# A change to a kernel

A Trainium2 kernel in raw Bass. Each change is traced through the code before it is run; then its result is given, and at the end why.

## The inputs

From the reference program:

~~~python
D_MODEL = 1024
BATCH = 1
SEQ = 512
DEPTH = 1
DEC_BATCH = 1
DEC_SEQ = 1024
PAST_LEN = 128
HEAD_DIM = 64
N_Q_A = 8
N_KV_A = 2
GROUP_A = N_Q_A // N_KV_A
N_HEADS_B = 8
WIDTH_A = N_Q_A * HEAD_DIM
WIDTH_B = N_HEADS_B * HEAD_DIM
MIX_WIDTH = WIDTH_A + WIDTH_B
KV_WIDTH_A = N_KV_A * HEAD_DIM
IN_PROJ_WIDTH = WIDTH_A + 2 * KV_WIDTH_A + 3 * WIDTH_B
Q_BLOCK = 128
GRID_W = 64
ROPE_AXIS_DIM = HEAD_DIM // 2
ROPE_THETA = 10000.0
NA_KH = 8
NA_KW = 16
D_FF = 2816
CONV_W = 3
PLE_DIM = 256
EPS = 1e-6
kernel_name = "hymba_gqa_natten_convffn_ple_encoder"
_drawn_inputs = setup_inputs
def setup_inputs(seed: int = 0) -> dict:
    key = jax.random.key(seed)
    ks = jax.random.split(key, 24)
    f32 = jnp.float32
    def nrm(k, shape, scale):
        return jax.random.normal(k, shape, f32) * scale
    def gain(k, shape):
        return 1.0 + 0.05 * jax.random.normal(k, shape, f32)
    return {
        "x_prompt": nrm(ks[0], (BATCH, SEQ, D_MODEL), 1.0),
        "x_sample": nrm(ks[1], (DEC_BATCH, DEC_SEQ, D_MODEL), 1.0),
        "p_prompt": nrm(ks[2], (DEPTH, BATCH, SEQ, PLE_DIM), 1.0),
        "p_sample": nrm(ks[3], (DEPTH, DEC_BATCH, DEC_SEQ, PLE_DIM), 1.0),
        "attn_norm": gain(ks[4], (DEPTH, D_MODEL)),
        "w_in": nrm(ks[5], (DEPTH, D_MODEL, IN_PROJ_WIDTH), D_MODEL ** -0.5),
        "q_norm_a": gain(ks[6], (DEPTH, HEAD_DIM)),
        "k_norm_a": gain(ks[7], (DEPTH, HEAD_DIM)),
        "rpb_b": nrm(ks[8], (DEPTH, N_HEADS_B, 2 * NA_KH - 1, 2 * NA_KW - 1), 0.1),
        "out_norm_a": gain(ks[9], (DEPTH, WIDTH_A)),
        "out_norm_b": gain(ks[10], (DEPTH, WIDTH_B)),
        "w_out": nrm(ks[11], (DEPTH, MIX_WIDTH, D_MODEL), MIX_WIDTH ** -0.5),
        "ffn_norm": gain(ks[12], (DEPTH, D_MODEL)),
        "w_up": nrm(ks[13], (DEPTH, D_MODEL, 2 * D_FF), D_MODEL ** -0.5),
        "conv_w": nrm(ks[14], (DEPTH, CONV_W, 2 * D_FF), CONV_W ** -0.5),
        "conv_b": nrm(ks[15], (DEPTH, 2 * D_FF), 0.02),
        "w_down": nrm(ks[16], (DEPTH, D_FF, D_MODEL), D_FF ** -0.5),
        "ple_norm": gain(ks[17], (DEPTH, D_MODEL)),
        "w_ple_gate": nrm(ks[18], (DEPTH, D_MODEL, D_MODEL), D_MODEL ** -0.5),
        "w_ple": nrm(ks[19], (DEPTH, PLE_DIM, D_MODEL), PLE_DIM ** -0.5),
        "final_norm": gain(ks[20], (D_MODEL,)),
    }
def setup_inputs(seed=0):
    import zlib
    import numpy as np
    out = dict(_drawn_inputs(seed))
    spreads = {}
    factors = {'conv_b': 4.965, 'ple_norm': 21.724}
    for name, (base, spread) in spreads.items():
        noise = np.random.default_rng([zlib.crc32(name.encode()), seed]).standard_normal(out[name].shape)
        drawn = base * np.exp(spread * noise) if base else spread * noise
        out[name] = __import__('jax').numpy.asarray(drawn.astype(out[name].dtype))
    for name, factor in factors.items():
        out[name] = (out[name] * factor).astype(out[name].dtype)
    return out
~~~

## The kernel

This version passes the check below. Parts that the changes do not touch are left out, as marked.

~~~python
from contextlib import ExitStack
import numpy as np
import concourse.bass as bass
from concourse import mybir
F32 = mybir.dt.float32
F32R = mybir.dt.float32r
ALU = mybir.AluOpType
ACT = mybir.ActivationFunctionType
AXX = mybir.AxisListType.X
P = 128
D = 1024
KT = D // P
TP, TS = 512, 1024
T = TP + TS
GT = 512
G = T // GT
DH = 64
NPAIR_A, NPAIR_B = 4, 4
NPAIR = NPAIR_A + NPAIR_B
# ... lines 20 to 23 left out
GRID = 64
NA_KH, NA_KW = 8, 16
RPB_R, RPB_C = 2 * NA_KH - 1, 2 * NA_KW - 1
NEG = 2.0 ** 100
QSCALE = 1.0 / np.sqrt(DH)
N_IN = 18
# ... lines 30 to 36 left out
NA_TILES = 5
ITEMS = 24
def item(m):
    s, n = divmod(m, 12)
    g, t = divmod(n, 4)
    return s, g, t, 3 * s + g
NA_ROWS, NA_COLS, VROWS = 8, 16, 4
NA_WIDE = P // VROWS
NA_LEFT = [min(max(NA_COLS * t - NA_KW // 2, 0), GRID - NA_WIDE) for t in range(GRID // NA_COLS)]
BLOCK_KEYS = VROWS * GRID
VBLOCKS = T // BLOCK_KEYS
KEY_BLOCKS = [(0, 2), (2, 3), (3, 3)]
TAB_BLOCK0 = [1, 1, 0]
TAB_ROWS, TAB_COLS = 4 * VROWS, NA_WIDE + NA_COLS
RPB_PADDED = (NA_ROWS + TAB_ROWS - 1, NA_COLS + TAB_COLS - 1)
def table_col(t):
    return NA_LEFT[t] - NA_COLS * t + NA_COLS
def window(kind, m):
    _, g, t, _ = item(m)
    if kind == "A":
        return (0, TP) if g == 0 else (TP, TS)
    block, n = KEY_BLOCKS[g]
# ... lines 59 to 67 stand in the diff
        def sem(name):
            return ctx.enter_context(nc.semaphore(name))
        base = ((nc.sbuf_base + 31) // 32) * 32
        KB = 1024
        class Region:
            def __init__(self, at):
                self.at = at
            def __call__(self, name, shape, dt=F32):
                h = nc.alloc_sbuf_tensor_at(name, [P] + list(shape), dt, offset=self.at)
                self.at += ((int(np.prod(shape)) * 4 + 31) // 32) * 32
# ... lines 78 to 88 left out
        rsum = c("rsum", [ITEMS])
        nmax = c("nmax", [ITEMS])
        rinv = c("rinv", [2, 4])
        ident = c("ident", [P])
        squares0 = c.at
# ... lines 94 to 96 left out
        gate_t = nc.alloc_sbuf_tensor_at("gate_t", [P, GT], F32, offset=squares0)
        assert c.at <= squares0 + 2 * KB, (c.at, squares0)
        B0 = squares0 + 2 * KB
# ... lines 100 to 105 left out
        H0 = c.at
        H = c("H", [KT, T])
        X0 = c.at
        END = nc.sbuf_usable_end
        def over(name, t, shape, dt=F32R, plus=0):
            return nc.alloc_sbuf_tensor_at(name, [P] + list(shape), dt, offset=t + plus)
        c = Region(H0)
        rstd = c("rstd", [T])
        slots = [c.at, c.at + 6 * KB]
# ... lines 115 to 117 left out
        late = c.at
# ... lines 119 to 121 left out
        oq, oql, oqh = over("oq", late, [T], F32), over("oql", late, [T]), over("oqh", late, [T], F32R, 6 * KB)
        qsq = over("qsq", late, [2, GT], F32, 12 * KB)
        mask_in, mask_r = over("mask_in", late, [T], F32, 16 * KB), over("mask_r", late, [T], F32R, 16 * KB)
        assert c.at == X0
# ... lines 126 to 131 left out
        obh = c("obh", [T], F32R)
        qs = c("qs", [G, GT])
        accx = c("accx", [2, GT])
        assert c.at <= END
        c = Region(late)
        QA0, KHA0, KLA0 = (c(name, [T]) for name in ("QA0", "KHA0", "KLA0"))
        c = Region(B0)
# ... lines 139 to 151 stand in the diff
        TR = c("TR", [TAB_ROWS, TAB_COLS])
        assert c.at <= H0 - 24 * KB, (c.at, H0)
        c = Region(X0)
        vraw = c("vraw", [T])
        acc_o = [c("acc_a", [T]), c("acc_b", [T])]
        sqo = c("sqo", [GT])
# ... lines 158 to 164 stand in the diff
        c = Region(X0 + 18 * KB)
        to = c("to", [2, 2, GT])
        sqh = c("sqh", [2, GT])
        assert c.at <= END
        c = Region(X0 + 6 * KB)
        u = c("u", [T])
# ... lines 171 to 174 left out
        assert c.at <= END, (c.at, END)
        c = Region(X0 + 6 * KB)
        acc_h = c("acc_h", [T])
        acc_g = nc.alloc_sbuf_tensor_at("acc_g", [P, 2, GT], F32, offset=X0 + 6 * KB)
        sqe = [gate_t, nc.alloc_sbuf_tensor_at("sqe", [P, GT], F32, offset=X0 + 10 * KB)]
        PH0 = nc.alloc_sbuf_tensor_at("PH0", [P, T], F32R, offset=X0 + 12 * KB)
        PL0 = nc.alloc_sbuf_tensor_at("PL0", [P, T], F32R, offset=X0 + 18 * KB)
        PH1 = nc.alloc_sbuf_tensor_at("PH1", [P, T], F32R, offset=X0 + 24 * KB)
        PL1 = nc.alloc_sbuf_tensor_at("PL1", [P, T], F32R, offset=X0 + 30 * KB)
        PH, PL = [PH0, PH1], [PL0, PL1]
        ps = ctx.enter_context(nc.psum_tensor("ps", [P, 8, GT], F32))
        def flat(t):
            return t.rearrange("p a b -> p (a b)")
# ... lines 188 to 190 left out
        def cols(g, n=GT):
            return slice(g * n, (g + 1) * n)
        c_ld = sem("c_ld")
        w_ld = [sem("w_ld0"), sem("w_ld1")]
        w_sc = sem("w_sc")
        w_hi = sem("w_hi")
        w_lo = sem("w_lo")
        w_done = sem("w_done")
        stage_end = [sem("stage_end")]
        stored = sem("stored")
# ... lines 201 to 203 left out
        def load_weight(sp, n, slot, wait=True):
            if wait:
                at_least(sp, w_lo, n - 1)
            src = a["w"][bass.ds(n, 1)].rearrange("a p n -> p (a n)")
            nc.sync.dma_start(raw[:, slot, :], src).then_inc(w_ld[slot], 16)
# ... lines 209 to 228 left out
        def three_pass(out, wh, wl, xh, xl, first, last):
            nc.tensor.matmul(out, wh, xh, start=first, stop=False)
            nc.tensor.matmul(out, wh, xl, start=False, stop=False)
            return nc.tensor.matmul(out, wl, xh, start=False, stop=last)
        def project(out, slot, g, ks=range(KT), first=True, last=True):
            for k in ks:
                mm = three_pass(out, WH[:, slot, cols(k, P)], WL[:, slot, cols(k, P)],
                                NH[:, k, cols(g)], NL[:, k, cols(g)], first and k == ks[0], last and k == ks[-1])
            return mm
        st_mm, st_std, st_r, st_bc, st_ok = (sem(f"st_{x}") for x in ("mm", "std", "r", "bc", "ok"))
# ... lines 239 to 251 left out
        def rms_spread(pe, call, b, number, bank, free=None):
# ... lines 253 to 255 left out
            for j in range(4):
                col = tok_r[:, 4 * b + j:4 * b + j + 1].to_broadcast([P, P])
                mm = nc.tensor.transpose(ps[:, bank, cols(j, P)], col, ident[:, :])
            mm.then_inc(st_bc, 1)
        def rms_row(act, number, bank, dst):
            act.wait_ge(st_bc, number)
            nc.scalar.activation(dst, ps[:, bank, :], ACT.Copy).then_inc(st_ok, 1)
        x_ld = [sem(f"x_ld{k}") for k in range(KT)]
        x_sq, x_acc, x_hi, x_lo = (sem(f"x_{x}") for x in ("sq", "acc", "hi", "lo"))
        p_rdy = sem("p_rdy")
        a_ev, b_ev = sem("a_ev"), sem("b_ev")
        q_sq, q_mean, q_std, q_rec, q_n, q_rot, q_part, q_fin = (
            sem(f"q_{x}") for x in ("sq", "mean", "std", "rec", "n", "rot", "part", "fin"))
        st_a, st_b, st_h = sem("st_a"), sem("st_b"), sem("st_h")
        a_hi, b_hi, h_hi, a_lo, b_lo, h_lo = (sem(x) for x in ("a_hi", "b_hi", "h_hi", "a_lo", "b_lo", "h_lo"))
        t_ldc = sem("t_ldc")
        BODIES = N_IN // 2
        PART = {(i, slot): "vqk"[(row - NA_TILES) % 3]
                for i in range(BODIES) for slot, row in ((0, 2 * i), (1, NA_TILES + i if i < NA_TILES else 2 * i + 1))
                if slot or i >= NA_TILES}
        ROW = {(i, slot): (2 * i + slot if i >= NA_TILES else NA_TILES + i) for i, slot in PART}
        HALF_EV, HALF_HI, HALF_LO, HALF_ST = (a_ev, b_ev), (a_hi, b_hi), (a_lo, b_lo), (st_a, st_b)
        def splits_before(i, slot):
            return sum(PART[x] != "v" for x in PART if x[1] == slot and x[0] < i)
        def stores_before(i, slot):
            return sum(16 if PART[x] == "v" else 32 for x in PART if x[1] == slot and x[0] < i)
        g_ld, begun, k_hi, k_lo, mk_ld, mk_hi, mk_st = (sem(x) for x in ("g_ld", "begun", "k_hi", "k_lo", "mk_ld", "mk_hi", "mk_st"))
        SMALL = [("eps", eps), ("ones_d", ones_d), ("ident", ident)]
# ... lines 284 to 294 left out
        def plain_view(t):
            return t[:] if len(t.shape) == 2 else flat(t[:])
# ... lines 297 to 302 left out
        def s1_sync(sp):
# ... lines 304 to 316 left out
            def store_plain(i, slot):
                row = ROW[i, slot]
                if PART[i, slot] == "v":
                    sp.wait_ge(HALF_EV[slot], 3 * (i + 1))
                    nc.sync.dma_start(a["qkv"][row], (ob if slot else oa)[:]).then_inc(HALF_ST[slot], 16)
                else:
                    sp.wait_ge(HALF_LO[slot], 3 * splits_before(i + 1, slot))
                    nc.sync.dma_start(a["qkh"][row], (obh if slot else oah)[:].bitcast(F32)).then_inc(HALF_ST[slot], 16)
                    nc.sync.dma_start(a["qkl"][row], (obl if slot else oal)[:].bitcast(F32)).then_inc(HALF_ST[slot], 16)
# ... lines 326 to 330 left out
            for i in range(1, BODIES):
# ... lines 332 to 346 left out
                if i == NA_TILES + 1:
                    sp.wait_ge(mk_st, 16)
                    sp.wait_ge(st_h, 32 * NA_TILES)
                    sp.wait_ge(q_mean, 3 * NA_TILES)
                    sp.wait_ge(q_fin, 3 * NA_TILES)
                    sp.wait_ge(x_lo, KT * G)
# ... lines 353 to 360 stand in the diff
            pool.sem_inc(w_sc, 2)
            for g in range(G):
                for k in range(1, KT):
                    pool.wait_ge(x_sq, KT * g + k + 1)
                    if k == 1:
                        if g > 1:
# ... lines 367 to 453 left out
        def s1_scalar(act):
            nc.scalar.dma_start(flat(gains[:]), a["gains"]).then_inc(g_ld, 16)
# ... lines 456 to 488 left out
            def row(g):
# ... lines 490 to 544 left out
        def s1_vector(dve):
# ... lines 546 to 561 left out
            def head_norm(i, g):
# ... lines 563 to 566 left out
                nc.vector.scalar_tensor_tensor(qn[:, g % 2, :], qs[:, g, :], qk_g[:, bass.ds(i, 1)], qstd[:, g % 2, :],
# ... lines 568 to 593 left out
            def out_plain(i, g, slot):
# ... lines 595 to 598 left out
                dst = (ob if slot else oa)[:, cols(g)]
                r = rstd[:, cols(g)]
                if PART[i, slot] == "q":
                    dst = dst.rearrange("p (t r c) -> p r t c", r=NA_ROWS, c=NA_COLS)
                    bank, r = (x.rearrange("p (r t c) -> p r t c", r=NA_ROWS, c=NA_COLS) for x in (bank, r))
                elif ROW[i, slot] > NA_TILES:
                    dst = dst.rearrange("p (b c r) -> p b r c", c=GRID, r=VROWS)
                    bank, r = (x.rearrange("p (b r c) -> p b r c", r=VROWS, c=GRID) for x in (bank, r))
                nc.vector.tensor_tensor(dst, bank, r, ALU.mult).then_inc(HALF_EV[slot], 1)
            def body(i):
                head = i <= NA_TILES
                first = out_plain if i >= NA_TILES else (lambda i, g, _: out_a(i, g))
# ... lines 611 to 613 left out
                first(i, 0, 0)
                if head:
                    head_norm(i - 1, 1)
                first(i, 1, 0)
# ... lines 618 to 620 left out
                first(i, 2, 0)
# ... lines 622 to 650 left out
            dve.wait_ge(st_ok, 2)
            out_a(0, 1)
            out_plain(0, 1, 1)
            dve.wait_ge(st_ok, 3)
            dve.wait_ge(t_ldc, 16 * len(LATER))
            out_a(0, 2)
            out_plain(0, 2, 1)
# ... lines 658 to 664 stand in the diff
        t_rdy, t_free = ([sem(f"{x}{b}") for b in range(2)] for x in ("t_rdy", "t_free"))
        ri_ok, r_rdy, pv_done, o_copy, o_sum, o_done, o_sq, o_acc, v_rdy, v_free = (
            sem(x) for x in ("ri_ok", "r_rdy", "pv_done", "o_copy", "o_sum", "o_done", "o_sq", "o_acc", "v_rdy", "v_free"))
        O_FREE = T_FREE = ACC_FREE_O = V_FREE = 1
        TBANK, PVBANK, RBANK, VBANK = 4, 6, 7, 3
        PVBANK_B = (6, 2)
        QROW = {"A": lambda i: (i, 4, 5), "B": lambda i: (i * 3 + 6, i * 3 + 7, i * 3 + 8)}
        def probs(m, w):
            return PR[:, m % 2, 0:w]
        def score_bank(m, w):
            return flat(ps[:, 2 * (m % 2):2 * (m % 2) + 2, :])[:, 0:w]
# ... lines 676 to 679 left out
            h = len(b) // 2
            return [b[:h] + b[2 * h:], b[h:2 * h]]
        def places(w):
            b0, b1 = split_blocks(w)
            return sorted((kb, kn, n) for n, (kb, kn) in enumerate(b0 + b1))
        def fills(kind, p, name):
# ... lines 686 to 699 stand in the diff
        def piece(name, row, s):
            return a[name][bass.ds(row, 1), cols(s, DH), :].rearrange("a p n -> p (a n)")
        def load_queries(kind, i, s):
            row = QROW[kind](i)[0]
            load_pieces((piece("qkh", row, s), piece("qkl", row, s)), QS[kind][s], q_ld[kind][s])
            if kind == "B":
                nc.sync.dma_start(Q2[s][0:DH, :], piece("qkh", row, s)).then_inc(q_ld["B"][s], 16)
        def load_keys(kind, i, s):
            row = QROW[kind](i)[1]
            load_pieces((piece("qkh", row, s),) * 2, KH[kind][s], k_ld[kind][s])
            load_pieces((piece("qkl", row, s),) * (2 if kind == "A" else 1), KL[kind][s], k_ld[kind][s])
# ... lines 711 to 719 stand in the diff
            return t[:, (m // 2) % 2, n0 * b:n0 * b + n, cols(m % 2, P)]
        def turned_src(b, n):
            return ps[:, TBANK + b, 0:n * P].rearrange("p (a c) -> p a c", c=P)
        def turned_dst_b(m, w):
# ... lines 724 to 731 stand in the diff
            if m % 4 == 1 and m >= 5 and not middle:
# ... lines 733 to 747 stand in the diff
                    step(kind, p, i, m, before, after)
            steps("A", 0, 0, range(LAP), None, "A")
            for kind, p0, n, then in (("A", 0, NPAIR_A, "B"), ("B", NPAIR_A, NPAIR_B, None)):
                with eng.Fori(0, n - 1) as i:
                    steps(kind, i + p0, i, range(LAP, ITEMS), kind, kind)
                    steps(kind, i + (p0 + 1), i + 1, range(LAP), kind, kind)
                steps(kind, p0 + n - 1, n - 1, range(LAP, ITEMS), kind, then)
                if then:
                    steps(then, p0 + n, 0, range(LAP), kind, then)
            step("B", NPAIR, None, 0, "B", None)
            step("B", NPAIR, None, 1, "B", None)
        def s2_sync(sp):
            def load_table(i, s):
                if not isinstance(i, int) or i or s:
                    sp.wait_ge(tab[1 - s], i + s)
                row = RPB_PADDED[1]
                for r in range(NA_ROWS):
                    src = bass.AP(tensor=a["rpb_tensor"], offset=(i * 2 + s) * (RPB_PADDED[0] * row) + row * r,
                                  ap=[[1, NA_COLS], [row, TAB_ROWS], [1, TAB_COLS]])
                    nc.sync.dma_start(TR[cols(r, NA_COLS), :, :], src).then_inc(t_ld[s], 16)
            def scored(p, s):
                sp.wait_ge(s_rdy, p * ITEMS + 12 * (s + 1))
            load_keys("A", 0, 1)
            load_queries("A", 0, 1)
            load_weight(sp, OUT0, 0)
            load_weight(sp, OUT0 + 1, 1)
# ... lines 774 to 782 stand in the diff
            load_masks(0)
            load_table(0, 0)
            with sp.Fori(1, NPAIR_A) as i:
                for s in range(2):
# ... lines 787 to 805 stand in the diff
            for n, (v, value) in enumerate(((neg1[:], -1.0), (acc_o[0][:], 0.0), (acc_o[1][:], 0.0))):
                at_least(pool, zeroed, n)
                nc.gpsimd.memset(v, value).then_inc(zeroed, 1)
            pool.wait_ge(zeroed, 3)
            scale_weight(pool, OUT0, 0, 1, OUT0 + 1)
            scale_weight(pool, OUT0 + 1, 1, 1, OUT0 + 2)
            def table(i, s):
                pool.wait_ge(t_ld[s], (i + 1) * (16 * NA_ROWS))
                if not isinstance(i, int) or i:
                    pool.wait_ge(m_done, i * ITEMS + ((NPAIR_A - 1) * ITEMS + 12 * (s + 1)))
                size = TAB_ROWS * TAB_COLS
                mirrored = bass.AP(tensor=TR, offset=size - 1, ap=[[size, P], [-VROWS * TAB_COLS, TAB_ROWS // VROWS], [-1, TAB_COLS], [-TAB_COLS, VROWS]])
                by_key = TE[s][:].rearrange("p a (b c) -> p a b c", c=VROWS)
                nc.gpsimd.tensor_tensor(by_key, mirrored, neg1[:].unsqueeze(1).unsqueeze(1).to_broadcast([P, TAB_ROWS // VROWS, TAB_COLS, VROWS]),
                                        ALU.mult).then_inc(tab[s], 1)
            def add(half, p, g):
                pool.wait_ge(o_sq, p * G + g + 1)
                pool.wait_ge(o_acc, p * G + g + ACC_FREE_O)
                v = acc_o[half][:, cols(g)]
                nc.gpsimd.tensor_tensor(v, v, sqo[:], ALU.add).then_inc(o_acc, 1)
            with pool.Fori(0, NPAIR_A - 1) as i:
                for g in range(G):
                    add(0, i, g)
            add(0, NPAIR_A - 1, 0)
            table(0, 0)
            add(0, NPAIR_A - 1, 1)
            add(0, NPAIR_A - 1, 2)
            table(0, 1)
            with pool.Fori(0, NPAIR_B - 1) as i:
                add(1, i + NPAIR_A, 0)
                table(i + 1, 0)
                add(1, i + NPAIR_A, 1)
                add(1, i + NPAIR_A, 2)
                table(i + 1, 1)
            for g in range(G):
# ... lines 841 to 847 stand in the diff
                    for j in range(6):
# ... lines 849 to 864 stand in the diff
                block, w = window("B", m)
                if m % 12 == 0:
                    pe.wait_ge(q_ld["B"][s], queries_landed("B", p))
                    pe.wait_ge(k_ld["B"][s], keys_landed("B", p))
                at = g * GT + t * P
                left = NA_LEFT[t] * VROWS
                out = by_block(ps[:, m % 2, 0:w])
                def keys(x):
                    return by_block(x[:].bitcast(F32R), BLOCK_KEYS)[:, block:block + w // P, left:left + P]
                nc.tensor.matmul(out, QS["B"][s][:, at:at + P].bitcast(F32R), keys(KH["B"][s]), start=True, stop=False)
                nc.tensor.matmul(out, Q2[s][:, at:at + P].bitcast(F32R), keys(KL["B"][s]), start=False, stop=True).then_inc(s_rdy, 1)
            def scores(kind, p, m):
                if kind == "B":
# ... lines 878 to 881 left out
                if m % 12 == 0:
                    pe.wait_ge(q_ld[kind][s], queries_landed(kind, p))
                    pe.wait_ge(k_ld[kind][s], keys_landed(kind, p))
# ... lines 885 to 891 left out
            def turn(kind, p, m):
                _, w = window(kind, m)
                pe.wait_ge(e_done, p * ITEMS + m + 1)
                if kind == "B":
                    pe.wait_ge(t_free[m % 2], fills("B", p, ("T", m)) - 1 + T_FREE)
                    for kb, kn in key_blocks(w):
                        mm = nc.tensor.transpose(ps[0:kn, TBANK + m % 2, cols(kb, P)], probs(m, w)[:, kb * P:kb * P + kn], ident[:, :])
                    mm.then_inc(t_rdy[m % 2], 1)
                    return
                for b, blocks in enumerate(split_blocks(w)):
                    pe.wait_ge(t_free[b], fills(kind, p, ("T", m)) - 1 + T_FREE)
                    for j, (kb, kn) in enumerate(blocks):
                        src = probs(m, w)[:, kb * P:kb * P + kn]
                        mm = nc.tensor.transpose(ps[0:kn, TBANK + b, cols(j, P)], src, ident[:, :])
                    mm.then_inc(t_rdy[b], 1)
            def norm_row(kind, p, b):
                pe.wait_ge(ri_ok, p * 6 + b + 1)
                pe.wait_ge(o_done, p * 6 + b + O_FREE)
                if kind == "B":
                    for t in range(4):
                        mm = nc.tensor.matmul(ps[cols(t % 2, DH), RBANK, cols(t // 2, P)], rinv[:, b % 2, t:t + 1].to_broadcast([P, DH]),
                                              ident[:, :], start=True, stop=True)
                    mm.then_inc(r_rdy, 1)
                    return
                for t in range(4):
                    mm = nc.tensor.transpose(ps[:, RBANK, cols(t, P)], rinv[:, b % 2, t:t + 1].to_broadcast([P, P]),
                                             ident[:, :])
                mm.then_inc(r_rdy, 1)
            def weigh(kind, p, b, m, queries):
                s = b // 3
                k0, w = window(kind, m)
                at = (m % 4) * P
                pe.wait_ge(t_free[0], fills(kind, p, ("T", m + queries // P - 1)) + T_FREE)
                pe.wait_ge(t_free[1], fills(kind, p, ("T", m + queries // P - 1)) + T_FREE)
# ... lines 926 to 928 left out
                for kb, kn, n in todo:
                    mm = nc.tensor.matmul(ps[cols(kb % 2, DH), PVBANK, at:at + queries], VA[s][0:kn, k0 // P + kb, :],
                                          PA[0:kn, (m // 2) % 2, n, c0:c0 + queries],
                                          start=kb < 2, stop=kb >= todo[-1][0] - 1)
                return mm
            def weigh_both(p, b, m, before):
# ... lines 935 to 949 stand in the diff
            def weigh_step(kind, p, m, before=None):
                if kind == "A" and m % 2 == 1:
                    mm = weigh(kind, p, (m - 3) // 4, m - 3, 2 * P)
                    if m % 4 == 1:
                        mm.then_inc(pv_done, 1)
                if kind == "B" and m % 2 == 0:
                    mm = weigh_both(p, (m - 2) // 4, m - 2, before)
                    if m % 4 == 0:
                        mm.then_inc(pv_done, 1)
            def step(kind, p, i, m, before, after):
                if i is not None:
                    if m + 2 < ITEMS:
                        pe.wait_ge(e_done if kind == "A" else m_done, p * ITEMS + m + 1)
                        scores(kind, p, m + 2)
                    elif after:
                        pe.wait_ge(e_done if kind == "A" else m_done, p * ITEMS + m + 1)
                        scores(after, p + 1, m + 2 - ITEMS)
                    turn(kind, p, m)
                if m >= 3 or kind == "B" and m == 2:
                    weigh_step(kind, p, m, before)
                elif m < 2 and before:
                    weigh_step(before, p - 1, m + ITEMS)
                if i is not None and m % 4 == 3:
                    norm_row(kind, p, m // 4)
                if i is not None:
                    new_values(kind, p, m, after, values_b)
            scores("A", 0, 0)
            values("A", 0, 0)
            scores("A", 0, 1)
            values("A", 0, 1)
            every_pair(pe, step)
        def s2_scalar(act):
# ... lines 982 to 990 stand in the diff
                act.wait_ge(m_done, p * ITEMS + m + 1)
                src = score_bank(m, w) if kind == "A" else SC[:, m % 2, 0:w]
                nc.scalar.activation(probs(m, w), src, ACT.Exp, bias=nmax[:, m:m + 1], scale=-1.0,
                                     accum_out=rsum[:, m:m + 1]).then_inc(e_done, 1)
            def turned(kind, p, m, b):
                _, w = window(kind, m)
                act.wait_ge(t_rdy[b], fills(kind, p, ("T", m)))
                if kind == "B":
                    nc.scalar.activation(turned_dst_b(m, w), turned_src(b, len(key_blocks(w))), ACT.Copy).then_inc(t_free[b], 1)
                else:
                    src = turned_src(b, len(split_blocks(w)[b]))
                    nc.scalar.activation(turned_dst(PA, m, w, b), src, ACT.Copy).then_inc(t_free[b], 1)
# ... lines 1003 to 1005 left out
            def out_copy(p, b):
                s, g = divmod(b, 3)
                act.wait_ge(pv_done, p * 6 + b + 1)
                act.wait_ge(o_done, p * 6 + b + O_FREE)
                nc.scalar.activation(osum[cols(s, DH), :], ps[DH:P, PVBANK, :], ACT.Copy).then_inc(o_copy, 1)
            def step(kind, p, i, m, before, after):
# ... lines 1012 to 1015 left out
                if kind == "A":
                    turned(kind, p, m, 0)
                    act.wait_ge(t_rdy[1], fills(kind, p, ("T", m)))
                elif m % 2 == 0:
                    turned(kind, p, m, 0)
                else:
                    act.wait_ge(t_rdy[1], fills(kind, p, ("T", m)))
                if m + 2 < ITEMS:
                    exps(kind, p, m + 2)
                elif after:
# ... lines 1026 to 1032 stand in the diff
                    out_copy(*over)
                if m == 3 and before is None:
                    act.wait_ge(all_stored, 1)
                if m == 3 and before:
                    square(p - 1, 2)
                if m == 19:
                    square(p, 0)
                if m == 23:
                    square(p, 1)
            def square(p, g):
                act.wait_ge(o_done, p * 6 + (3 + g + 1 + O_FREE))
                act.wait_ge(o_acc, p * G + g + ACC_FREE_O)
                src = H[:, bass.ds(p, 1), cols(g)].rearrange("p a n -> p (a n)")
                nc.scalar.activation(sqo[:], src, ACT.Square).then_inc(o_sq, 1)
            exps("A", 0, 0)
            values(0, 0)
            exps("A", 0, 1)
            values(0, 1)
            every_pair(act, step)
        def s2_vector(dve):
# ... lines 1053 to 1061 stand in the diff
                if kind == "A":
                    dve.wait_ge(s_rdy, p * ITEMS + m + 1)
                    nc.vector.tensor_reduce(nmax[:, m:m + 1], score_bank(m, w), AXX, ALU.min).then_inc(m_done, 1)
                else:
                    dve.wait_ge(e_done, p * ITEMS + m - 1)
                    dve.wait_ge(s_rdy, p * ITEMS + m + 1)
                    if m % 12 == 0:
                        dve.wait_ge(tab[s], p - NPAIR_A + 1)
                    dve.sem_inc(dve_passed, 1)
                    at = table_col(t) * VROWS
                    bias = TE[s][:, TAB_BLOCK0[g]:TAB_BLOCK0[g] + w // P, at:at + P]
# ... lines 1073 to 1075 left out
            def turned(kind, p, m):
                _, w = window(kind, m)
                dve.wait_ge(t_rdy[1], fills(kind, p, ("T", m)))
                if kind == "B":
# ... lines 1080 to 1082 left out
            def inverse(p, b):
                dve.wait_ge(e_done, p * ITEMS + 4 * b + 4)
                nc.vector.reciprocal(rinv[:, b % 2, :], rsum[:, 4 * b:4 * b + 4]).then_inc(ri_ok, 1)
            def out(kind, p, b):
                s, g = divmod(b, 3)
                rows = cols(s, DH)
                if kind == "B":
                    dve.wait_ge(pv_done, p * 6 + b + 1)
                    dve.wait_ge(o_copy, p * 6 + b + 1)
                    dst = H[rows, bass.ds(p, 1), cols(g)].rearrange("p a n -> p (a n)")
                    dst = dst.rearrange("p (r t c) -> p t r c", r=NA_ROWS, c=NA_COLS)
                    for half, done in enumerate((o_sum, o_done)):
                        v, r = (x.rearrange("p (t r c) -> p t r c", t=2, c=NA_COLS)
                                for x in (ps[cols(half, DH), PVBANK_B[b % 2], 0:2 * P], rspread[cols(half, DH), :]))
                        nc.vector.tensor_tensor(dst[:, half::2], v, r, ALU.mult).then_inc(done, 1)
                    return
                dve.wait_ge(o_copy, p * 6 + b + 1)
                nc.vector.tensor_tensor(osum[rows, :], ps[0:DH, PVBANK, :], osum[rows, :], ALU.add).then_inc(o_sum, 1)
                dve.wait_ge(o_sum, p * 6 + b + 1)
                dve.wait_ge(r_rdy, p * 6 + b + 1)
                dst = H[rows, bass.ds(p, 1), cols(g)].rearrange("p a n -> p (a n)")
                nc.vector.tensor_tensor(dst, osum[rows, :], ps[rows, RBANK, :], ALU.mult).then_inc(o_done, 1)
            def step(kind, p, i, m, before, after):
                own = kind if m > 1 else before
                over = read_out(kind, p, m, before, False)
                if i is not None:
                    if after is None and m in (20, 21):
                        split_lo(dve, OUT0 + m - 20, m - 20)
                    if m + 2 < ITEMS:
                        row_max(kind, p, m + 2)
                    elif after:
                        row_max(after, p + 1, m + 2 - ITEMS)
                    if kind == "A" or m % 2 == 1:
                        turned(kind, p, m)
                if over and own == "B":
                    out("B", *over)
# ... lines 1119 to 1125 stand in the diff
                        ready = read_out(kind, p, m - 1, before, False)
                        if ready and (kind if m > 2 else before) == "A":
                            out("A", *ready)
            row_max("A", 0, 0)
            values(0, 0)
            row_max("A", 0, 1)
            values(0, 1)
            every_pair(dve, step)
        oh_hi, oh_lo, r_free, r_t, r_s, h_up, h_sq, h_acc, acc_zero = (
            sem(x) for x in ("oh_hi", "oh_lo", "r_free", "r_t", "r_s", "h_up", "h_sq", "h_acc", "acc_zero"))
        o_rdy = sem("o_rdy")
        n_hi, n_lo, u_done, c_ok, tap, gl_ok, mul_ok, m_hi, m_lo, d_rdy, h_add = (
            sem(x) for x in ("n_hi", "n_lo", "u_done", "c_ok", "tap", "gl_ok", "mul_ok", "m_hi", "m_lo", "d_rdy", "h_add"))
        e_cen, e_tap, e_gl, e_mul, e_hi, e_lo, e_rdy, e_add, f_sq, f_acc, f_hi, f_lo = (
            sem(x) for x in ("e_cen", "e_tap", "e_gl", "e_mul", "e_hi", "e_lo", "e_rdy", "e_add", "f_sq", "f_acc", "f_hi", "f_lo"))
        p_ld, p_hi, p_lo = sem("p_ld"), sem("p_hi"), sem("p_lo")
        acc_zero3, pl_rdy, gt_rdy, g_t, g_sig, g_mul, g_up, g_sq, g_acc, y_dve, y_pool, y_act, warmed = (
            sem(x) for x in ("acc_zero3", "pl_rdy", "gt_rdy", "g_t", "g_sig", "g_mul", "g_up", "g_sq", "g_acc", "y_dve", "y_pool", "y_act", "warmed"))
# ... lines 1144 to 1165 left out
        def s3_pool(pool):
            pool.sem_inc(h_acc, 1)
            pool.wait_ge(pv_done, NPAIR * 6)
# ... lines 1169 to 1193 left out
        def s3_tensor(pe):
# ... lines 1195 to 1212 left out
            def body(i, first=False):
                for second in range(2):
                    n = i * 2 + (OUT0 + second)
                    if first and second == 0:
# ... lines 1217 to 1228 left out
        def s3_scalar(act):
            act.wait_ge(pv_done, NPAIR * 6)
# ... lines 1231 to 1241 left out
            def squares(i, second):
                for g in range(G):
# ... lines 1244 to 1246 left out
                    src = H[:, bass.ds(i * 2 + second, 1), cols(g)].rearrange("p a n -> p (a n)")
                    nc.scalar.activation(sqh[:, (3 * second + g) % 2, :], src, ACT.Square).then_inc(h_sq, 1)
# ... lines 1249 to 1271 left out
        def s3_vector(dve):
# ... lines 1273 to 1278 left out
            def merge(i, second, g):
# ... lines 1280 to 1282 left out
                for half in range(2):
                    nc.vector.tensor_tensor(to[:, g % 2, half, :], ps[:, 2 * g + half, :],
                                            acc_o[half][:, cols(g)], ALU.mult).then_inc(r_free, 1)
# ... lines 1286 to 1345 left out
        def s4_pool(pool):
            pool.sem_inc(h_add, H_FREE)
            pool.sem_inc(mul_ok, 1)
# ... lines 1349 to 1454 left out
        def s4_scalar(act):
# ... lines 1456 to 1459 left out
            def centre(j, gate):
# ... lines 1461 to 1466 left out
                nc.scalar.activation((cg if gate else ca)[:], u[:], ACT.Identity, bias=convb[:, bass.ds(f, 1)],
                                     scale=convw[:, bass.ds(f, 1), 1:2].rearrange("p a b -> p (a b)")).then_inc(c_ok, 1)
# ... lines 1469 to 1516 left out
        def s4_vector(dve):
            for g in range(G):
                group_recip(dve, CALL4, g)
            def taps(j, gate, n):
                dve.wait_ge(w_done, n + 1)
                at_least(dve, tap, j * 8 + 4 * gate)
                nc.vector.tensor_tensor(u[:], flat(ps[:, 3 * gate:3 * gate + 3, :]), rstd_h[:], ALU.mult).then_inc(u_done, 1)
# ... lines 1524 to 1572 left out
            for x, chunk in enumerate(CHUNKS):
                nc.vector.tensor_tensor(u[:, chunk], flat(ps[:, 3:6, :])[:, chunk], rstd_h[:, chunk], ALU.mult).then_inc(u_done, 1)
# ... lines 1575 to 1626 left out
        def gate_ready(eng, q, x):
# ... lines 1628 to 1630 left out
            else:
                eng.wait_ge(gt_rdy, 4 * q + sum(y[1] < G - 1 for y in UNITS[q][:x + 1]))
# ... lines 1633 to 1635 left out
        def s5_sync(sp):
            for n in range(PLE0 + 2, NW):
                load_weight(sp, n, n % 2)
            for g in range(G):
                for m in range(KT):
                    if m < Y_DVE[g]:
                        sp.wait_ge(y_dve, sum(Y_DVE[:g]) + m + 1)
                    else:
                        sp.wait_ge(y_pool, KT * g - sum(Y_DVE[:g]) + m - Y_DVE[g] + 1)
                    nc.sync.dma_start(a["yT"][cols(m, P), cols(g)], H[:, m, cols(g)]).then_inc(stored, 16)
            sp.wait_ge(stored, 16 * KT * G)
        def s5_pool(pool):
# ... lines 1648 to 1652 left out
            for g in range(1, G):
                pool.wait_ge(st_ok, ROW6 + g + 1)
                pool.wait_ge(y_act, KT * (g + 1) - sum(Y_DVE[:g + 1]))
# ... lines 1656 to 1658 left out
        def s5_tensor(pe):
# ... lines 1660 to 1694 left out
            for q in range(NQ):
                if q:
                    pe.wait_ge(w_lo, PLE0 + 3 * q + 1)
                    for c in range(6):
                        pe.wait_ge(g_mul, 6 * (q - 1) + UNITS[q - 1].index(divmod(c, G)) + 1)
# ... lines 1700 to 1825 left out
        block = ctx.enter_context(nc.Block())
# ... lines 1827 to 1866 left out
def shape_constants():
# ... lines 1868 to 1873 left out
    first = k[k % 32 < 16]
# ... lines 1875 to 1935 left out
def program(nc, arrays):
# ... lines 1937 to 1942 left out
    a["qkv"] = nc.dram_tensor("qkv", (N_IN, P, T), F32, kind="Internal").ap()
# ... lines 1944 to 1958 left out
~~~

## The check

Each version is built for the chip and then run in the instruction-level simulator with its race detector on. The run must end, and the outputs must be finite and agree with the reference within bounds. A version can fail by a data race, a semaphore race, a deadlock, NaN or inf, wrong values, a read of memory that it has not written, or a refusal by the build. The simulator fills memory that was never written with NaN and refuses most reads of bytes that still belong to an earlier tile.

## Change 1, to the kernel above

~~~diff
--- before.py
+++ after.py
@@ -59,9 +59,7 @@
     return block, n * P
 def key_blocks(width):
     return [(k, min(P, width - P * k)) for k in range(-(-width // P))]
-V1_AT = 7
-V0_AT = ITEMS - 1
-VFILLS = 3
+V_FIRST = ITEMS - 1
 def build(nc, a):
     ctx = ExitStack()
     with ctx:
@@ -139,13 +137,13 @@
         QB0, Q1, KHB0, KH1, KLB0, KL1 = (c(name, [T]) for name in ("QB0", "Q1", "KHB0", "KH1", "KLB0", "KL1"))
         QS, KH, KL = ({"A": [x, y], "B": [z, y]} for x, y, z in ((QA0, Q1, QB0), (KHA0, KH1, KHB0), (KLA0, KL1, KLB0)))
         value_home = c.at
-        VA = [nc.alloc_sbuf_tensor_at(f"VA{s}", [P, T // P, DH], F32, offset=value_home + 6 * KB * s) for s in range(2)]
+        VA = [nc.alloc_sbuf_tensor_at(f"VA{s}", [P, T // P, DH], F32, offset=value_home + 3 * KB * s) for s in range(2)]
         c = Region(value_home + 12 * KB)
         probs_home = c.at
         PA = c("PA", [2, TS // P, 2 * P])
-        VF = [nc.alloc_sbuf_tensor_at(f"VF{s}", [P, len(NA_LEFT) * VBLOCKS, DH], F32, offset=value_home + 6 * KB * s) for s in range(2)]
         PF = nc.alloc_sbuf_tensor_at("PF", [P, 2, 3, 2 * P], F32, offset=probs_home)
         lows_home = c.at
+        VF = c("VF", [VBLOCKS, len(NA_LEFT), P])
         c = Region(lows_home + 16 * KB)
         PR = c("PR", [2, TS])
         SC = c("SC", [2, 3 * P])
@@ -158,7 +156,7 @@
         osum = c("osum", [GT])
         TE = [c(f"TE{s}", [TAB_ROWS // VROWS, TAB_COLS * VROWS]) for s in range(2)]
         rspread = c("rspread", [2 * P])
-        Q2 = [c("Q2_0", [T]), nc.alloc_sbuf_tensor_at("Q2_1", [P, T], F32, offset=lows_home)]
+        Q2 = [c("Q2_0", [T]), nc.alloc_sbuf_tensor_at("Q2_1", [P, T], F32, offset=value_home + 6 * KB)]
         assert c.at <= END, (c.at, END)
         c = Region(X0)
         rstd_h = c("rstd_h", [T])
@@ -353,8 +351,7 @@
                     sp.wait_ge(x_acc, (KT - 1) * G)
                     load_queries("A", 0, 0)
                     load_keys("A", 0, 0)
-                    for s in range(2):
-                        load_values("A", 0, s)
+                    load_values("A", 0)
             sp.wait_ge(t_ldc, 16 * len(LATER))
         def s1_pool(pool):
             nc.gpsimd.memset(warm[:], 0.0).then_inc(begun, 1)
@@ -658,7 +655,8 @@
             for i in range(1, BODIES):
                 body(i)
         t_ld, tab = ([sem(f"{x}{s}") for s in range(2)] for x in ("t_ld", "tab"))
-        q_ld, k_ld, v_ld = ({kind: [sem(f"{x}{kind}{s}") for s in range(2)] for kind in "AB"} for x in ("q_ld", "k_ld", "v_ld"))
+        q_ld, k_ld = ({kind: [sem(f"{x}{kind}{s}") for s in range(2)] for kind in "AB"} for x in ("q_ld", "k_ld"))
+        v_ld = {kind: sem(f"v_ld{kind}") for kind in "AB"}
         all_stored = sem("all_stored")
         zeroed, pe_passed, dve_passed = sem("zeroed"), sem("pe_passed"), sem("dve_passed")
         s_rdy, m_done, e_done = sem("s_rdy"), sem("m_done"), sem("e_done")
@@ -686,14 +684,12 @@
             if kind == "A":
                 return name[1] + 1 if name[0] == "V" else p * ITEMS + (name[1] + 3)
             return (p - NPAIR_A) * (ITEMS // 2) + (NPAIR_A * ITEMS + 2 + name[1] // 2 + 1)
-        def value_fills(p, s, k):
-            return (p - NPAIR_A) * (2 * VFILLS) + (VFILLS * s + k)
+        def value_fills(p, block):
+            return (p - NPAIR_A) * VBLOCKS + block
         def keys_landed(kind, p):
             return 64 if kind == "A" else (p - NPAIR_A) * 48 + 64
         def queries_landed(kind, p):
             return p * 32 + 32 if kind == "A" else (p - NPAIR_A) * 48 + 64
-        def values_landed(kind, p):
-            return 16 if kind == "A" else (p - NPAIR_A) * 16 + 16
         def load_pieces(src, dst, done):
             for half, x in enumerate(src):
                 nc.sync.dma_start(dst[cols(half, DH), :], x).then_inc(done, 16)
@@ -711,9 +707,9 @@
         def load_masks(s):
             nc.sync.dma_start(Q2[s][DH:P, :], a["na_mask"][0:DH]).then_inc(q_ld["B"][s], 16)
             nc.sync.dma_start(KL["B"][s][DH:P, :], a["na_mask"][DH:P]).then_inc(k_ld["B"][s], 16)
-        def load_values(kind, i, s):
+        def load_values(kind, i):
             row = QROW[kind](i)[2]
-            nc.sync.dma_start(vraw[cols(s, DH), :], piece("qkv", row, s)).then_inc(v_ld[kind][s], 16)
+            nc.sync.dma_start(vraw[:], a["qkv"][bass.ds(row, 1)].rearrange("a p n -> p (a n)")).then_inc(v_ld[kind], 16)
         def turned_dst(t, m, w, b):
             n0 = len(split_blocks(w)[0])
             n = len(split_blocks(w)[b])
@@ -724,8 +720,8 @@
             return PF[:, (m // 2) % 2, 0:len(key_blocks(w)), cols(m % 2, P)]
         def value_src(b):
             return ps[:, TBANK + b, 0:6 * DH].rearrange("p (a c) -> p a c", c=DH)
-        def value_part(s, k):
-            return VF[s][:, 8 * k:8 * k + 8, :], ps[:, VBANK, :].rearrange("p (a c) -> p a c", c=DH)
+        def value_part(block):
+            return flat(VF[:, block, :, :]), ps[:, VBANK, :]
         def read_out(kind, p, m, before, middle):
             if m == 1 and before and not middle:
                 return p - 1, 5
@@ -733,15 +729,12 @@
                 return p, (m - 5) // 4
             return None
         LAP = 4
-        def new_values(kind, p, m, after, values_b, mine=range(VFILLS)):
-            k = m - V1_AT
-            if kind == "B" and k in mine:
-                values_b(p, 1, k)
-            k = m + 1
-            if kind == "B" and 0 < k and k in mine:
-                values_b(p, 0, k)
-            if m == V0_AT and after == "B" and 0 in mine:
-                values_b(p + 1, 0, 0)
+        def new_values(kind, p, m, after, values_b, mine=range(VBLOCKS)):
+            block = m + 1
+            if kind == "B" and block in mine:
+                values_b(p, block)
+            if m == V_FIRST and after == "B" and 0 in mine:
+                values_b(p + 1, 0)
         def every_pair(eng, step):
             def steps(kind, p, i, ms, before, after):
                 for m in ms:
@@ -774,9 +767,8 @@
             sp.wait_ge(st_a, stores_before(BODIES, 0))
             sp.wait_ge(st_b, stores_before(BODIES, 1))
             sp.sem_inc(all_stored, 1)
-            for s in range(2):
-                sp.wait_ge(t_rdy[1], fills("A", 0, ("V", s)))
-                load_values("B", 0, s)
+            sp.wait_ge(t_rdy[1], fills("A", 0, ("V", 1)))
+            load_values("B", 0)
             load_queries("B", 0, 0)
             load_keys("B", 0, 0)
             sp.wait_ge(mk_st, 16)
@@ -787,19 +779,18 @@
                     scored(i - 1, s)
                     load_queries("A", i, s)
             scored(NPAIR_A - 1, 1)
+            load_table(0, 1)
+            load_queries("B", 0, 1)
             load_keys("B", 0, 1)
-            sp.wait_ge(pv_done, NPAIR_A * 6)
-            load_queries("B", 0, 1)
             load_masks(1)
-            load_table(0, 1)
             with sp.Fori(1, NPAIR_B) as i:
+                sp.wait_ge(v_rdy, value_fills(i + (NPAIR_A - 1), VBLOCKS))
+                load_values("B", i)
                 for s in range(2):
                     scored(i + (NPAIR_A - 1), s)
+                    load_table(i, s)
                     load_queries("B", i, s)
                     load_keys("B", i, s)
-                    sp.wait_ge(v_rdy, value_fills(i + (NPAIR_A - 1), s, VFILLS))
-                    load_values("B", i, s)
-                    load_table(i, s)
         def s2_pool(pool):
             for s, count in ((o_done, O_FREE), (o_acc, ACC_FREE_O), (t_free[0], T_FREE), (t_free[1], T_FREE), (v_free, V_FREE)):
                 pool.sem_inc(s, count)
@@ -841,7 +832,7 @@
                 add(1, NPAIR - 1, g)
         def s2_tensor(pe):
             def values(kind, p, s):
-                pe.wait_ge(v_ld[kind][s], values_landed(kind, p))
+                pe.wait_ge(v_ld["A"], 16)
                 for b in range(2):
                     pe.wait_ge(t_free[b], fills(kind, p, ("V", s)) - 1 + T_FREE)
                     pe.sem_inc(pe_passed, 1)
@@ -849,16 +840,14 @@
                         mm = nc.tensor.transpose(ps[:, TBANK + b, cols(j, DH)], vraw[cols(s, DH), cols(6 * b + j, P)],
                                                  ident[cols(s, DH), cols(s, DH)])
                     mm.then_inc(t_rdy[b], 1)
-            def values_b(p, s, k):
-                if k == 0:
-                    pe.wait_ge(v_ld["B"][s], values_landed("B", p))
-                pe.wait_ge(v_free, value_fills(p, s, k) + V_FREE)
+            def values_b(p, block):
+                if block == 0:
+                    pe.wait_ge(v_ld["B"], (p - NPAIR_A) * 16 + 16)
+                pe.wait_ge(v_free, value_fills(p, block) + V_FREE)
                 pe.sem_inc(pe_passed, 1)
-                for j in range(8):
-                    left, block = divmod(8 * k + j, VBLOCKS)
-                    at = block * BLOCK_KEYS + NA_LEFT[left] * VROWS
-                    keys = vraw[cols(s, DH), at:at + P]
-                    mm = nc.tensor.transpose(ps[:, VBANK, cols(j, DH)], keys, ident[cols(s, DH), cols(s, DH)])
+                for j, left in enumerate(NA_LEFT):
+                    at = block * BLOCK_KEYS + left * VROWS
+                    mm = nc.tensor.transpose(ps[:, VBANK, cols(j, P)], vraw[:, at:at + P], ident[:, :])
                 mm.then_inc(v_rdy, 1)
             def scores_b(p, m):
                 s, g, t, _ = item(m)
@@ -935,15 +924,14 @@
                 s = b // 3
                 for half in range(2):
                     pe.wait_ge(t_free[half], fills("B", p, ("T", m + half)) + T_FREE)
-                if m % 12 < 4:
-                    pe.wait_ge(v_free, value_fills(p, s, VFILLS - 1 + m % 12 // 2) + V_FREE)
+                if m < 12 and m % 4 == 0:
+                    pe.wait_ge(v_free, value_fills(p, sum(KEY_BLOCKS[m // 4])) + V_FREE)
                 if m % 4 == 0:
                     pe.wait_ge(o_done, p * 6 + b - 1 + (before == "A" and m == 0) + O_FREE)
                 first, w = window("B", m)
                 for kb, kn in key_blocks(w):
                     for half in range(2):
-                        block = VBLOCKS * ((m + half) % 4) + first + kb
-                        mm = nc.tensor.matmul(ps[cols(half, DH), PVBANK_B[b % 2], cols((m // 2) % 2, P)], VF[s][0:kn, block, :],
+                        mm = nc.tensor.matmul(ps[cols(half, DH), PVBANK_B[b % 2], cols((m // 2) % 2, P)], VF[0:kn, first + kb, (m + half) % 4, cols(s, DH)],
                                               PF[0:kn, (m // 2) % 2, kb, cols(half, P)],
                                               start=kb == 0, stop=kb == len(key_blocks(w)) - 1)
                 return mm
@@ -982,9 +970,9 @@
             def values(p, s):
                 act.wait_ge(t_rdy[0], fills("A", p, ("V", s)))
                 nc.scalar.activation(VA[s][:, 0:6, :], value_src(0), ACT.Copy).then_inc(t_free[0], 1)
-            def values_b(p, s, k):
-                act.wait_ge(v_rdy, value_fills(p, s, k) + 1)
-                dst, src = value_part(s, k)
+            def values_b(p, block):
+                act.wait_ge(v_rdy, value_fills(p, block) + 1)
+                dst, src = value_part(block)
                 nc.scalar.activation(dst, src, ACT.Copy).then_inc(v_free, 1)
             def exps(kind, p, m):
                 _, w = window(kind, m)
@@ -1026,7 +1014,7 @@
                     exps(after, p + 1, m + 2 - ITEMS)
                 if after is None and m in (19, 20):
                     split_hi(act, OUT0 + m - 19, m - 19, OUT0 + m - 18)
-                new_values(kind, p, m, after, values_b, (0, 2))
+                new_values(kind, p, m, after, values_b, (0, 2, 4))
                 if kind == "B" and m % 4 == 3:
                     spread_copy(p, m // 4)
                 if over and own == "A":
@@ -1053,9 +1041,9 @@
             def values(p, s):
                 dve.wait_ge(t_rdy[1], fills("A", p, ("V", s)))
                 nc.vector.tensor_copy(VA[s][:, 6:12, :], value_src(1)).then_inc(t_free[1], 1)
-            def values_b(p, s, k):
-                dve.wait_ge(v_rdy, value_fills(p, s, k) + 1)
-                nc.vector.tensor_copy(*value_part(s, k)).then_inc(v_free, 1)
+            def values_b(p, block):
+                dve.wait_ge(v_rdy, value_fills(p, block) + 1)
+                nc.vector.tensor_copy(*value_part(block)).then_inc(v_free, 1)
             def row_max(kind, p, m):
                 s, g, t, _ = item(m)
                 _, w = window(kind, m)
@@ -1119,7 +1107,7 @@
                 if i is not None:
                     if m % 4 == 2:
                         inverse(p, m // 4)
-                    new_values(kind, p, m, after, values_b, (1,))
+                    new_values(kind, p, m, after, values_b, (1, 3, 5))
                     if m == 3 and before is None:
                         dve.wait_ge(all_stored, 1)
                     if m % 4 == 2:
~~~

### Trace

1. The diff, in its order.
 - `V1_AT`, `V0_AT`, `VFILLS` become `V_FIRST = 23`.
 - `VA1` moves from +6 KB to +3 KB of `value_home`. The two `VF{s}` tiles become one `VF [6, 4, 128]` at `lows_home`. `Q2_1` moves to `value_home + 6 KB`.
 - Stage 1 loads the A values with one DMA. `v_ld` becomes one semaphore per kind.
 - `value_fills` counts six blocks per pair. `new_values` schedules blocks 0 to 5. `value_part` addresses `VF` by block in bank 3.
 - SP: one B value load, `load_table` earlier, the `pv_done` wait removed, and the `v_rdy` wait at the top of the loop.
 - PE: four 128x128 transposes per block, new `v_free` waits and new `VF` indices in `weigh_both`.
 - ACT evacuates blocks 0, 2, 4; DVE evacuates 1, 3, 5.

2. Addresses. One `VA` holds 12*64*4 = 3072 bytes, so the pair fills `value_home` +0 to +6 KB exactly. `Q2_1` is 1536*4 = 6 KB and fills +6 to +12 KB. `PA` starts at +12 KB and takes 2*8*256*4 = 16 KB, so `lows_home` is +28 KB. `VF` is 6*4*128*4 = 12288 bytes, inside the 16 KB gap before `PR`. `PF` (6 KB) stays in `PA`'s range. Nothing else declared in this region overlaps, and the total is unchanged because `c` restarts at `lows_home + 16 * KB`. Stage 3's pool and scalar parts start behind `pv_done` of `NPAIR * 6`, after the last `VF` read.

3. Does the removed wait `sp.wait_ge(pv_done, NPAIR_A * 6)` leave an overwrite open? The loads after it write `Q1`, `Q2_1`, the mask rows of `KL1`, and `TR`. `scored(NPAIR_A - 1, 1)` waits `s_rdy` >= 96, so every A matmul reading `Q1`, `KH1` and `KL1` has finished. `Q2_1` touches neither `VA` tile, which late A weighing still reads. `TR` is guarded by `sp.wait_ge(tab[1 - s], i + s)`, here `tab[0]` >= 1. That closes it.

4. Can the earlier `load_table` stall SP for ever? `load_table(0, 1)` needs pool `table(0, 0)`, behind `add(0, 3, 0)`, whose square ACT issues at m = 19 of pair 3. Pair 3's queries and pair 4's half 0 were already issued. In the loop, i = 1: `load_table(1, 0)` needs `tab[1]` >= 1; `table(0, 1)` follows `add(0, 3, 2)`, fed by `square` at m = 3 of pair 4. `load_table(1, 1)` needs `tab[0]` >= 2, after the square at m = 19 of pair 4; the queries behind it are first needed at item 12 of pair 5. For i = 2, `tab[1]` >= 2 needs the square at m = 3 of pair 5, while pair 6's queries are first needed at the end of pair 5. The last trip has the same shape. No cycle appears.

5. Load counts. `load_values("A", 0)` adds 16 to `v_ld["A"]`, and PE waits 16. The 128-row load equals the two former 64-row pieces of the same row. The first B load follows `t_rdy[1]` >= 2; PE issues bank 0's transposes before bank 1's, and the Trainium skill's TensorE page says that matmuls complete in program order, so both halves of `vraw` are read out. Pair p waits 16*(p-4)+16: 16, 32, 48, 64, one DMA each. The next load waits `v_rdy` >= 6i, the last block's transpose, so `vraw` is not overwritten early and the loads never share an interval on the semaphore.

6. Schedule of fills. Block 0 of pair p comes at m = 23 of pair p-1 through `m == V_FIRST and after == "B"`; blocks 1 to 5 come at m = 0 to 4. PE waits `v_free` >= 6(p-4)+block+1, with one initial credit: 1, 2, 3, 4, 5, 6, then 7 for the next pair's block 0. ACT and DVE wait `v_rdy` >= 6(p-4)+block+1, each for its own block. Only one evacuation is ever outstanding, so increments from two engines cannot meet a wait in either order. The sets (0, 2, 4) and (1, 3, 5) cover `range(6)` once, and `after` is "B" at the end of A and inside B's loop, and `None` at the end.

7. Bank 3. At the A to B turn, item 23 of A has its scores in banks 2 and 3. PE's `turn("A", 3, 23)` waits for `e_done` of item 23 before `values_b(4, 0)`, so ACT has finished reading, and DVE's minimum was finished before that exp. In B, scores use banks 0 and 1 and outputs use 6 and 2. Bank 3 belongs to the values alone, and `v_free` separates the transposes from ACT and DVE reads.

8. Is the single `VF` overwritten while the previous pair still reads it? Blocks 0 and 1 are last read by items 12 to 15, weighed by step 16. Block 2 is last read by items 16 to 19, weighed by step 20; its refill is at m = 1 of the next pair. Blocks 3 to 5 are read by items 20 to 23. Items 22 and 23 are weighed by `weigh_step(before, p - 1, m + ITEMS)` at m = 0, before PE issues block 3's transposes at m = 2. The `v_rdy` that releases the DVE write comes from that later PE instruction, which completes after the weighing matmuls. Ordered.

9. Is a block read before it is filled? Item group 0 starts at PE step 2: `sum(KEY_BLOCKS[0])` = 2, wait `v_free` >= 3, blocks 0 and 1 in. Group 1: 5, wait 6, blocks 0 to 4 in. Group 2: 6, wait 7, all in. Half 1 (m >= 12) has no wait, but the same PE has already passed the wait for all six. Pair p adds 6(p-4) throughout.

10. Do the extra evacuations lock the engines together? PE step 3 ends with block 4, needing DVE's block 3 from step 2. DVE reaches it after `row_max` of item 4 (scores issued early in PE step 2) and `inverse` (exp 3, ACT step 1). PE's `norm_row` in step 3 also needs the previous pair's last output: DVE does it at step 1 for B, or at step 2 after block 3 for A, the latter with ACT's copy issued at step 1 after block 2. ACT takes block 4 before `spread_copy` and `square`, so neither holds it. DVE's block 5 at step 4 waits only on PE step 4, which needs block 4 from ACT step 3. No cycle is visible.

11. Values and operands. The transpose of `vraw[:, at:at + P]` gives key partitions by 128 channels; column `j*128 + s*64 + d` lands in `VF[:, block, j, s*64 + d]`. `weigh_both` reads block `first + kb`, left index `(m + half) % 4`, which is `t`, and `cols(s, DH)`. The largest `at` is 5*256 + 32*4 = 1408, and +128 = 1536 = T. Four outputs fill exactly one 2 KB bank. Copies are fp32 from PSUM to SBUF on ACT and DVE, as those engines permit. All 128 partitions of all 24 slots are written, so no NaN fill is reached.

12. Weighing. No fault was met. The riskiest new access is the refill of `VF` blocks 3 to 5 while the previous pair's items 22 and 23 are pending; PE's weighing at m = 0 ahead of `values_b` at m = 2, with DVE behind `dve.wait_ge(v_rdy, value_fills(p, block) + 1)`, closes it. The omitted lines around `scores_b` and `read_out` leave a small remainder. The forecast is a pass.

Verdict before the run: it passes the check (chance of passing: 88 in 100).

### Result

The version deadlocked.

~~~text
DeadlockException: Deadlock detected!
simulate(): machine quiescent with 23 timeline(s) still parked — deadlock:
  Core 0: PE waits for DVE, DVE waits for PE.
  The program has branches, so an instruction said to be still to come may never run.
  Core 0: PE is stuck at I-3188 (Matmult, kernel.py:934): o_done (Sem184) is 24 and must be >= 25. DVE I-9206 (TensorTensor, kernel.py:1092) would add 1, but comes 3 instructions after I-9201, where DVE is stuck; 12 more instructions would add to it.
  Core 0: DVE is stuck at I-9201 (TensorCopy, kernel.py:1046): v_rdy (Sem187) is 3 and must be >= 4. PE I-3197 (Matmult, kernel.py:850) would add 1, but comes 8 instructions after I-3188, where PE is stuck; 8 more instructions would add to it.
  Core 0: PL is stuck at I-819 (EventSemaphore, just before kernel.py:816): o_sq (Sem185) is 11 and must be >= 12. ACT I-7247 (Activation, kernel.py:1034) would add
~~~

## Trying a fix

The message has PE at `weigh_both`, needing `o_done` >= 25 and seeing 24, and DVE at its `values_b` copy, needing `v_rdy` >= 4 and seeing 3. For p = 4, b = 0 and `before == "A"`, PE's count is 24 - 1 + 1 + 1 = 25: the last A output must have left bank 6. PE asks at m = 2, before its `new_values` transposes block 3. DVE at m = 2 copies block 3 before `out("A", *ready)`. Each waits for the other. The new block set `(1, 3, 5)` set this off; step 10 weighed only PE's `norm_row` at step 3. PL's `o_sq` line, cut short, likely follows. DVE must finish that output before waiting for block 3. Moving the DVE call leaves PE's order and every count alone. Only this A-to-B turn has `out("A")` beside a DVE fill.

~~~diff
--- before.py
+++ after.py
@@ -1108,5 +1108,4 @@
                     if m % 4 == 2:
                         inverse(p, m // 4)
-                    new_values(kind, p, m, after, values_b, (1, 3, 5))
                     if m == 3 and before is None:
                         dve.wait_ge(all_stored, 1)
@@ -1115,4 +1114,5 @@
                         if ready and (kind if m > 2 else before) == "A":
                             out("A", *ready)
+                    new_values(kind, p, m, after, values_b, (1, 3, 5))
             row_max("A", 0, 0)
             values(0, 0)
~~~

The last A output needs `o_copy` from ACT's step 1 and `r_rdy` from PE's step 23, both independent of block 3. It raises `o_done` to 25, PE weighs and transposes block 3, and DVE copies it. PE's block 4 then waits for that copy, which nothing later holds. No count or address changes. The remaining risk is a race or wrong value that the deadlock hid, mainly in the moved `VF` and `Q2_1` beside left-out lines. A pass is likely. Chance of passing: 88 in 100.

The patched version passed the check.

The run confirms that the wait cycle is gone and that no further fault shows in the simulator; the patched version was not run on a chip. The patch cures the fault: it only reorders DVE's step 2 at the A-to-B turn, with no wait or count added. DVE's copy of block 3 now stands behind A's last output there, and nothing of the change is given up. The code shows no other place to mend.

## Why change 1 failed

The rule comes from the code's issue order: a wait holds everything behind it on its engine, so an output that PE needs before a transpose may not stand on DVE behind the wait for that transpose. The old schedule kept to this, because DVE took only k = 1, at m = 0 for half 0 and at m = 8 for half 1. The wait at m = 0 was for transposes that PE issues before it needs A's last output, and no value wait stood ahead of that output in DVE's step 2.

A chip would likely hang too (not run): the Trainium skill's page on debugging hangs names unsatisfiable semaphore waits as a cause, and its TensorE page makes VectorE strict FIFO and keeps matmuls in program order.

The trace in hindsight. Step 10 went wrong. It noted that DVE makes A's last output "at step 2 after block 3", but tested that order only against `norm_row` in PE step 3. It assumed that PE step 2 reaches block 3's transposes unhindered. `weigh_both`, which step 9 had already placed at PE step 2, carries an `o_done` wait with the term `(before == "A" and m == 0)`, which exists for that turn. Setting PE's order (weigh, then fill) beside DVE's order (evacuate, then output) shows the cycle from printed lines.

"No cycle is visible" in step 10 and "No fault was met" in step 12 are false. Step 4 is not refuted: the square at m = 3 of pair 4 is likely held up only by the cycle between PE and DVE, and the patched version passes with the same `load_table` order.

To carry over. When a change moves an evacuation into another loop step, write out both engines' order within that step at the turn between phases, and evaluate every semaphore wait in it, including terms special to the turn, against what stands behind the moved wait.
